# A change to a kernel

A Trainium2 kernel in Tile for eight cores. Each change is traced through the code before it is run; then its result is given, and at the end why.

## The inputs

From the reference program:

~~~python
D_MODEL = 1024
BATCH = 1
SEQ = 512
DEPTH = 2
HEAD_DIM = 64
ROPE_THETA = 10000.0
NORM_EPS = 1e-6
PLE_DIM = 256
BLOCK = 128
A_HEADS = 8
IDX_HEADS = 8
IDX_DIM = 64
TOPK_MAX = 256
B_HEADS = 8
B_KV_HEADS = 2
B_WINDOW = 128
C_HEADS = 8
C_PATTERNS = ((128, 1), (512, 4), (2048, 16))
D_HEADS = 4
D_QK_DIM = 64
D_V_DIM = 128
A_WIDTH = A_HEADS * HEAD_DIM
B_WIDTH = B_HEADS * HEAD_DIM
C_WIDTH = C_HEADS * HEAD_DIM
D_WIDTH = D_HEADS * D_V_DIM
EVEN_SPLITS = (A_WIDTH, HEAD_DIM, HEAD_DIM, IDX_HEADS * IDX_DIM, IDX_DIM, IDX_HEADS, A_WIDTH,
               B_WIDTH, B_KV_HEADS * HEAD_DIM, B_KV_HEADS * HEAD_DIM, B_WIDTH)
ODD_SPLITS = (C_WIDTH, C_WIDTH, C_WIDTH, C_WIDTH,
              D_HEADS * 2 * D_QK_DIM, D_HEADS * 2 * D_QK_DIM, D_WIDTH, D_WIDTH)
kernel_name = 'hybrid_dsa_swa_dilated_diff_trunk'
~~~

The reference program's inputs, by name, type and shape, before any split over the cores:

~~~text
x: bfloat16 [1, 512, 1024]
p: bfloat16 [2, 1, 512, 256]
norm_gain: bfloat16 [2, 1024]
w_in_even: bfloat16 [1, 1024, 3016]
w_out_even: bfloat16 [1, 1024, 1024]
a_q_gain: bfloat16 [1, 64]
a_k_gain: bfloat16 [1, 64]
idx_k_gain: bfloat16 [1, 64]
b_q_gain: bfloat16 [1, 64]
b_k_gain: bfloat16 [1, 64]
b_sinks: bfloat16 [1, 8]
w_in_odd: bfloat16 [1, 1024, 4096]
w_out_odd: bfloat16 [1, 1024, 1024]
c_q_gain: bfloat16 [1, 64]
c_k_gain: bfloat16 [1, 64]
d_q_gain: bfloat16 [1, 64]
d_k_gain: bfloat16 [1, 64]
d_lambda_q1: bfloat16 [1, 64]
d_lambda_k1: bfloat16 [1, 64]
d_lambda_q2: bfloat16 [1, 64]
d_lambda_k2: bfloat16 [1, 64]
d_subln_gain: bfloat16 [1, 128]
ple_norm_gain: bfloat16 [2, 1024]
w_ple_gate: bfloat16 [2, 1024, 1024]
w_ple_proj: bfloat16 [2, 256, 1024]
~~~

## The kernel

This version passes the check below. Parts that the changes do not touch are left out, as marked.

~~~python
import math
import numpy as np
import concourse.bass as bass
from concourse import mybir
NCORE = 8
SEQ = 512
TOK = 64
EPS = 1e-6
NEG = -1e30
NIT = 9
WARM_TOPK = 2
LAMBDA_INIT = 0.8 - 0.6 * math.exp(-0.3)
# ... lines 13 to 24 left out
def _core_tables():
    cos, sin = _rope_tables()
    small = np.zeros((NCORE, 128, 133 + NIT), np.float32)
# ... lines 28 to 44 left out
def _shared_tables():
    cos, sin = _rope_tables()
    bias = np.zeros((128, 1024), np.float32)
# ... lines 48 to 65 left out
def kernel(tc, ins, outs):
    nc = tc.nc
    F32, BF, H = mybir.dt.float32, mybir.dt.bfloat16, mybir.dt.float16
    ACT = mybir.ActivationFunctionType
    OP = mybir.AluOpType
    X = mybir.AxisListType.X
    V, S, G, T = nc.vector, nc.scalar, nc.gpsimd, nc.tensor
    groups = [list(range(NCORE))]
    pid_sp = nc.sync.partition_id()
# ... lines 75 to 84 left out
        np.concatenate([ident_np, fold_np, np.ones((128, 128), np.float32)], 1), name="c_misc"
# ... lines 86 to 90 left out
    with es:
        es.enter_context(tc.manual_schedule())
        cp = es.enter_context(tc.sbuf_pool(name="const", bufs=1))
        wp = es.enter_context(tc.sbuf_pool(name="work", bufs=2))
        pz = es.enter_context(tc.psum_pool(name="pz", bufs=2))
# ... lines 96 to 98 left out
        def ct(shape, dt, name, tag=None):
            return cp.tile(shape, dt, name=name, tag=tag or name)
        banks = [po.tile([128, 2, 256], F32, name=f"bank{i}") for i in range(2)]
        turn = [0]
# ... lines 103 to 109 stand in the diff
        xv = ins["x"][0]
        nc.sync.dma_start(out=xt[0:64, :], in_=xv)
# ... lines 112 to 119 stand in the diff
                eng.dma_start(out=g6[:, i, :], in_=ins[nm][0].partition_broadcast(128))
        we = ins["w_in_even"][0].rearrange("(c p) n -> p c n", p=128)
        def wload(ap, n, name, tag=None):
            t = ct([128, ap.shape[1], n], BF, name, tag)
# ... lines 124 to 128 left out
        nc.sync.dma_start(out=xt[64:128, :], in_=xv)
        gload(nc.scalar, [(1, "a_k_gain"), (2, "idx_k_gain"), (4, "b_k_gain")])
        small = ct([128, 133 + NIT], F32, "small")
        nc.sync.dma_start(out=small[:], in_=small_d[bass.ds(pid_sp * 128, 128), :])
        wiq = wload(we[:, :, 640:1152], 512, "wiq")
# ... lines 134 to 136 left out
        nc.sync.dma_start(out=big[:], in_=big_d[bass.ds(pid_sp * 128, 128), :])
        gload(nc.sync, [(0, "a_q_gain"), (3, "b_q_gain")])
        sink = ct([128, 8], BF, "sink")
        nc.sync.dma_start(out=sink[:], in_=ins["b_sinks"][0].partition_broadcast(128))
        wbq = wload(we[:, :, 1736:2248], 512, "wbq")
        lamv = ct([128, 4, 64], BF, "lamv")
        subg = ct([128, 1], BF, "subg")
        pin = ct([64, 2, 256], BF, "pin")
        waq = ct([128, 8, 512], BF, "waq")
        wgt = ct([128, 8, 2, 512], BF, "wgt")
# ... lines 147 to 153 stand in the diff
        def wg_load(i):
            wgate[i] = wload(ins["w_ple_gate"][i].rearrange("(c p) n -> p c n", p=128), 1024, f"wg{i}", ("wg0", "woe")[i])
        def wp_load(i):
            wproj[i] = wload(ins["w_ple_proj"][i].rearrange("(c p) n -> p c n", p=128), 1024, f"wp{i}", ("wp0", "w2")[i])
        def loads_b():
            nc.sync.dma_start(out=waq[:], in_=we[:, :, 0:512])
            nc.sync.dma_start(out=wgt[:, :, 1, :], in_=we[:, :, 2504:3016])
            nc.sync.dma_start(out=wgt[:, :, 0, :], in_=we[:, :, 1224:1736])
            nc.sync.dma_start(out=pin[:], in_=ins["p"].rearrange("d b t n -> t (d b) n"))
            nc.sync.dma_start(out=rope1[:].rearrange("p a t d -> p (a t d)"), in_=rope_d[:])
            gload(nc.sync, [(5, "c_q_gain"), (6, "d_q_gain"), (7, "c_k_gain"), (8, "d_k_gain")])
            later["woe"] = wload(ins["w_out_even"][0].rearrange("(c p) n -> p c n", p=128), 1024, "woe")
            wg_load(0)
            wp_load(0)
# ... lines 168 to 176 stand in the diff
            later["wdg"] = wload(wod[:, :, 3584:4096], 512, "wdg", "wbq")
            wp_load(1)
            later["woo"] = wload(ins["w_out_odd"][0].rearrange("(c p) n -> p c n", p=128), 1024, "woo", "wgt")
        epsc = ct([128, 1], F32, "epsc")
        G.memset(epsc[:], EPS)
        onesb = ct([128, 128], BF, "onesb")
        G.memset(onesb[:], 1.0)
        vb = ct([64, 10, 128], H, "vb")
# ... lines 185 to 190 stand in the diff
        fold = misc[:, 128:256]
        ones32 = misc[:, 256:384]
        def warm(n, rhs, dst):
            for _ in range(n):
                T.matmul(dst, lhsT=identh[0 : rhs.shape[0], :] if rhs.dtype == H else identb[0 : rhs.shape[0], :], rhs=rhs, start=True, stop=True)
        def rsqrt(out, v, scale=1.0, bias=None, newton=False):
            ln = wp.tile(list(out.shape), F32, name="ln", tag="ln%d" % out.shape[1])
            S.activation(ln[:], v, ACT.Ln, scale=scale, bias=0.0 if bias is None else bias)
            S.activation(out, ln[:], ACT.Exp, scale=-0.5)
            if newton:
                V.scalar_tensor_tensor(ln[:], out, -0.5, out, OP.mult, OP.mult)
                V.tensor_tensor(ln[:], ln[:], v, OP.mult)
                V.scalar_tensor_tensor(out, ln[:], 1.5, out, OP.add, OP.mult)
        def bc(ap, n):
            return ap.unsqueeze(1).to_broadcast([ap.shape[0], n, ap.shape[1]])
        ptx = pt.tile([128, 8, 64], BF, name="ptx", tag="pt")
        for c in range(8):
            T.transpose(ptx[:, c, :], xt[0:64, c * 128 : (c + 1) * 128], identb[0:64, 0:64])
# ... lines 209 to 215 stand in the diff
        V.tensor_copy(gT[:].rearrange("p a c -> p (a c)"), ptg[:])
        xg = wp.tile([128, 8, 64], F32, name="xg", tag="f512", bufs=1)
        hhi = ct([128, 8, 64], H, "hhi")
        hlo = ct([128, 8, 64], H, "hlo")
        V.tensor_tensor(xg[:], ptx[:], gT[:, 0, :].unsqueeze(2).to_broadcast([128, 8, 64]), OP.mult)
        V.tensor_copy(hhi[:], xg[:])
        V.tensor_tensor(hlo[:], xg[:], hhi[:], OP.subtract)
        sqj = wp.tile([128, 1024], BF, name="sqj", tag="P")
        ssx = ct([128, 1], F32, "ssx")
        S.activation(sqj[:], xt[:], ACT.Square, accum_out=ssx[:])
        ms = ct([128, 1], F32, "ms")
        V.tensor_scalar(ms[:], ssx[:], 1.0 / 1024, EPS, OP.mult, OP.add)
        ep = ct([128, 1], F32, "ep")
        V.tensor_scalar(ep[:], ms[:], EPS, None, OP.mult)
# ... lines 230 to 234 left out
        G.tensor_copy(tk[0][0:64, 0, :], g6[0:64, 1, :])
        G.tensor_copy(tk[0][64:128, 0, :], g6[64:128, 2, :])
        G.tensor_copy(tk[0][:, 1, :], g6[:, 4, :])
        G.tensor_tensor(tk[1][:, :, 0:32], bc(sinr[:, 0:32], 2), tk[0][:, :, 32:64], OP.mult)
        G.tensor_tensor(tk[1][:, :, 32:64], bc(sinr[:, 32:64], 2), tk[0][:, :, 0:32], OP.mult)
        G.tensor_tensor(tk[0][:], tk[0][:], bc(cosr, 2), OP.mult)
        hl = (hhi, hlo)
        def proj(out_fn, rhs_fn):
            for c in range(8):
                for i in range(2):
                    for hf in range(2):
                        T.matmul(
                            out_fn(hf),
                            lhsT=hl[i][:, c, :],
                            rhs=rhs_fn(hf, c),
# ... lines 250 to 261 stand in the diff
            E.tensor_tensor(t1, z, cg, OP.mult)
            E.tensor_tensor(t2[:, :, 0:32], z[:, :, 32:64], sg[:, :, 0:32], OP.mult)
            E.tensor_tensor(t2[:, :, 32:64], z[:, :, 0:32], sg[:, :, 32:64], OP.mult)
            E.tensor_tensor(t1, t1, t2[:], OP.add)
        def qtrans(q, name):
            qT = ct([128, 2, 4, 128], H, name + "T")
            for f in range(2):
                tp = pt.tile([128, 4, 128], H, name="tpq", tag="pt")
                for j in range(4):
                    T.transpose(tp[:, j, :], q[:, j, f * 64 : f * 64 + 128], identh[:])
                (S.copy if f else V.tensor_copy)(qT[:, f], tp[:])
            return qT
        zk = pz.tile([128, 512], F32, name="zk", tag="z")
        proj(lambda hf: zk[hf * 64 : hf * 64 + 64, 0:64], lambda hf, c: (wik if hf else wkv)[:, c, 0:64])
        proj(
# ... lines 277 to 281 left out
        for off, n, w, wo in ((0, 64, wkv, 64), (64, 128, w2, 128)):
# ... lines 283 to 293 left out
        V.tensor_reduce(ssk[:], sqk[:], X, OP.add)
        V.tensor_scalar(ssk[:], ssk[:], 1.0 / 64, ep[:], OP.mult, OP.add)
        rsk = wp.tile([128, 2], F32, name="rsk", tag="rsk", bufs=1)
        lnk = wp.tile([128, 2], F32, name="lnk", tag="lnk", bufs=1)
        S.activation(lnk[:], ssk[:], ACT.Ln)
        S.activation(rsk[:], lnk[:], ACT.Exp, scale=-0.5)
        V.tensor_tensor(t2k[:, :, 0:32], zk3[:, :, 32:64], tk[1][:, :, 0:32], OP.mult)
        V.tensor_tensor(t2k[:, :, 32:64], zk3[:, :, 0:32], tk[1][:, :, 32:64], OP.mult)
        V.tensor_tensor(t1k[:], t1k[:], t2k[:], OP.add)
        V.scalar_tensor_tensor(lnk[:], rsk[:], -0.5, rsk[:], OP.mult, OP.mult)
        V.tensor_tensor(lnk[:], lnk[:], ssk[:], OP.mult)
        V.scalar_tensor_tensor(rsk[:], lnk[:], 1.5, rsk[:], OP.add, OP.mult)
        V.tensor_tensor(t1k[:], t1k[:], rsk[:].unsqueeze(2).to_broadcast([128, 2, 64]), OP.mult)
        kq = wp.tile([128, 2, 128], H, name="kq", tag="kq", bufs=1)
        V.tensor_copy(kq[:, :, 0:64], t1k[:])
# ... lines 309 to 318 stand in the diff
        kdst = kTa[:, 2:10].rearrange("p r a t -> p r (a t)")
        with tc.collective(replica_groups=groups, shared_outs=[va[:], vb[:, 2:10], kdst], sems=3) as cc:
            r1, r2, r3 = cc.sems
# ... lines 322 to 324 left out
            G.tensor_copy(waq[0:1, 0, 0:1], kTo[0:1, 0:1])
# ... lines 326 to 329 left out
        t1i = wp.tile([128, 4, 64], F32, name="t1i", tag="t1")
        rope_to(V, t1i[:], ziq, bc(cosr, 4), bc(sinr, 4), 4)
        iqh = wp.tile([128, 4, 192], H, name="iqh", tag="qhl")
# ... lines 333 to 340 stand in the diff
            S.copy(zs_[:], z)
            sq = wp.tile([128, 4, 64], F32, name="sq" + name, tag="sq")
            S.activation(sq[:], z, ACT.Square)
            return zs_, sq
        def q_stat(sq, name):
            ss = wp.tile([128, 4], F32, name="ss", tag="ss")
            V.tensor_reduce(ss[:], sq[:], X, OP.add)
            rs = ct([128, 4], F32, "rs" + name)
            rsqrt(rs[:], ss[:], scale=1.0 / 64, bias=ep[:])
            return rs
        def q_tab(gi, name):
            tb = ct([128, 64], F32, name + "c"), ct([128, 64], F32, name + "s")
            G.tensor_tensor(tb[0][:], cosr, g6[:, gi, :], OP.mult)
            G.tensor_tensor(tb[1][:, 0:32], sinr[:, 0:32], g6[:, gi, 32:64], OP.mult)
            G.tensor_tensor(tb[1][:, 32:64], sinr[:, 32:64], g6[:, gi, 0:32], OP.mult)
            return tb
        def q_rope(zs_, tb, rs):
            t1 = wp.tile([128, 4, 64], F32, name="t1q", tag="t1")
            rope_to(G, t1[:], zs_[:], bc(tb[0][:], 4), bc(tb[1][:], 4), 4)
            G.tensor_tensor(t1[:], t1[:], rs[:].unsqueeze(2).to_broadcast([128, 4, 64]), OP.mult)
            return t1
        def q_hl(t1, name):
            q = wp.tile([128, 4, 192], H, name=name + "h", tag="qhl")
            S.copy(q[:, :, 0:64], t1[:])
            S.copy(q[:, :, 128:192], t1[:])
# ... lines 366 to 378 stand in the diff
                T.matmul(sc[:], lhsT=iqT[:, f, j, :], rhs=ikA, start=(f == 0), stop=(f == 1))
# ... lines 380 to 399 stand in the diff
        G.tensor_tensor(mxs[:], small[:, 133 : 133 + NIT], mx[:].to_broadcast([128, NIT]), OP.mult)
        def sigmoid(out, z, scale=1.0, E=V):
            E.tensor_scalar(z, z, -40.0 / scale, None, OP.max)
            S.activation(out, z, ACT.Exp, scale=-scale)
            S.activation(out, out, ACT.Ln, bias=1.0)
            S.activation(out, out, ACT.Exp, scale=-1.0)
        def gate_mm(w, rhs):
            zg = oh("zg")
            for j in range(4):
# ... lines 409 to 417 stand in the diff
        def silu_b(zz, zc, name, tag=None):
            sg = ct([128, 4, 64], F32, name, tag)
            S.activation(sg[:], zc[:], ACT.Exp, scale=-1.0)
            S.activation(sg[:], sg[:], ACT.Ln, bias=1.0)
            S.activation(sg[:], sg[:], ACT.Exp, scale=-1.0)
            G.tensor_tensor(sg[:], sg[:], zz[:], OP.mult)
            return sg
        def softmax_rows(sp, bias, n, init, perm=None, tg=""):
            sm = wp.tile([128, n], F32, name="sm", tag="sm" + tg)
            m = wp.tile([128, 1], F32, name="m", tag="m")
            V.tensor_tensor_reduce(sm[:], sp, bias, 0.125, init, OP.add, OP.max, m[:])
            nm = wp.tile([128, 1], F32, name="nm", tag="nm")
            V.tensor_scalar(nm[:], m[:], -1.0, None, OP.mult)
            P = wp.tile([128, n], H, name="P", tag="P" + tg)
# ... lines 432 to 442 left out
        st = {}
        def b_scores(j):
            sc = ps.tile([128, 512], F32, name="scb", tag="s")
            for f in range(2):
                T.matmul(sc[:, 0:192], lhsT=st["bqT"][:, f, j, :], rhs=st["kw"][:, :, j // 2, :], start=(f == 0), stop=(f == 1))
            st["sc", j] = sc
        def b_max(j):
            st["sm", j] = softmax_rows(st["sc", j][:, 0:192], big[:, 512:704], 192, sinkf[:, j : j + 1])
        def b_exp(j):
            softmax_exp(st["sm", j])
            st["es", j] = wp.tile([128, 1], F32, name="es_", tag="es_")
            S.activation(st["es", j][:], sinkf[:, j : j + 1], ACT.Exp, bias=st["sm", j][1][:])
        def b_scale(j):
            den = st["sm", j][3]
            V.tensor_tensor(den[:], den[:], st["es", j][:], OP.add)
            scale_rows(st["sm", j][2], den)
        def b_tr(j):
            tp = pt.tile([64, 3, 128], H, name="tpb", tag="pt")
            for s in range(3):
                T.transpose(tp[:, s, :], st["sm", j][2][:, s * 64 : s * 64 + 64], identh[:])
            st["tp", j] = tp
        def b_cp(j):
            st["PT", j] = wp.tile([64, 3, 128], H, name="PTb", tag="PTb")
            S.copy(st["PT", j][:], st["tp", j][:])
        def b_pv(j):
            for hf in range(2):
                for s in range(3):
                    T.matmul(
                        st["oB"][hf * 64 : hf * 64 + 64, j, :],
                        lhsT=st["vw"][:, s, (j // 2) * 64 : (j // 2) * 64 + 64],
                        rhs=st["PT", j][:, s, hf * 64 : hf * 64 + 64],
                        start=(s == 0),
                        stop=(s == 2),
                    )
# ... lines 477 to 492 stand in the diff
                tp = pt.tile([128, 4, 128], H, name="tpq", tag="pt")
                for j in range(4):
                    T.transpose(tp[:, j, :], q[:, j, f * 64 : f * 64 + 128], identh[:])
                st[name, f] = tp
        def qtr_cp(name):
            V.tensor_copy(st[name][:, 0], st[name, 0][:])
            S.copy(st[name][:, 1], st[name, 1][:])
        sinkf = ct([128, 4], F32, "sinkf")
        for hf in range(2):
            G.tensor_copy(
                sinkf[hf * 64 : hf * 64 + 64, :],
                sink[hf * 64 : hf * 64 + 64, :].rearrange("p (j e) -> p e j", e=2)[:, hf],
# ... lines 505 to 561 stand in the diff
            u1 = wp.tile([128, 1], BF, name="u1", tag="u1")
            S.activation(junk2[:], zs[:], ACT.Sign, scale=-1.0, bias=md[:, 1:2], accum_out=ca[:])
# ... lines 564 to 581 stand in the diff
        V.scalar_tensor_tensor(lo[:], mx[:], -5e-7, md[:, 2:3], OP.mult, OP.add)
        mlo = ct([128, 512], BF, "mlo")
        mhi = ct([128, 512], BF, "mhi")
        need = ct([128, 1], F32, "need")
# ... lines 586 to 601 stand in the diff
        aqT = st["aqT"]
        oA = oh("oA")
        perm = ("p (r j i) -> p j r i", "p (j r i) -> p j r i", dict(r=8, j=4))
        def a_scores(j):
            sc = ps.tile([128, 512], F32, name="sca", tag="s")
            for f in range(2):
                T.matmul(sc[:], lhsT=aqT[:, f, j, :], rhs=akA, start=(f == 0), stop=(f == 1))
            return sc
        def a_tr(P):
            tp = pt.tile([128, 4, 128], H, name="tpa", tag="pt")
            for s in range(4):
                T.transpose(tp[:, s, :], P[:, s * 128 : s * 128 + 128], identh[:])
            return tp
        def a_cp(j, tp):
            PT = wp.tile([128, 4, 128], H, name="PT", tag="PT")
# ... lines 617 to 650 left out
        b_scale(2)
        t2_ = a_tr(m2[2])
        a_pv(1, p1)
        b_max(3)
        b_exp(3)
        p2 = a_cp(2, t2_)
        b_tr(2)
# ... lines 658 to 660 left out
        b_scale(3)
        b_cp(2)
        p3 = a_cp(3, t3_)
# ... lines 664 to 694 stand in the diff
            for c in range(8):
                T.matmul(pss[:], lhsT=onesb[:], rhs=sqs[c // 4][:, c % 4, :], start=(c == 0), stop=(c == 7))
            return pss
        def mm4(w, rhs, nk, h, name, k0=0, o=None):
            o = oh(name)
            for n in range(4):
                for kc in range(nk):
                    nn = h * 4 + n
                    T.matmul(o[:, n, :], lhsT=w[:, kc, nn * 128 : (nn + 1) * 128], rhs=rhs(kc), start=(kc == 0), stop=(kc == nk - 1))
            return o
        def square_half(src, name):
            sq = wp.tile([128, 4, 64], BF, name=name, tag="sqh")
            S.activation(sq[:], src, ACT.Square)
            return sq
        def post(i, xin, yt, wo, name, x2):
# ... lines 710 to 713 left out
            for h in range(2):
                V.tensor_tensor(x1[:, HALF[h], :], os_[h][:], xin[:, HALF[h], :], OP.add)
                sqs.append(square_half(x1[:, HALF[h], :], name + "sq"))
                V.scalar_tensor_tensor(
                    hg[:, HALF[h], :], x1[:, HALF[h], :], 1.0 / 32,
                    gT[:, 2 + i, HALF[h]].unsqueeze(2).to_broadcast([128, 4, 64]), OP.mult, OP.mult,
# ... lines 720 to 723 left out
            rsqrt(r[:], pss[:], scale=1.0 / 1024, bias=epsc[:])
            zgs = [mm4(wgate[i], lambda kc: hg[:, kc, :], 8, h, name + "z") for h in range(2)]
            zr = [None, None]
            th = [None, None]
            for h in range(2):
                zr[h] = wp.tile([128, 4, 64], F32, name="zr", tag="zz")
# ... lines 730 to 741 stand in the diff
                yield h
        x2 = ct([128, 8, 64], F32, "x2")
        h1 = ct([128, 8, 64], H, "h1")
        sq2 = []
        for h in post(0, xT[:], yT, later["woe"], "l0", x2[:]):
            V.tensor_tensor(h1[:, HALF[h], :], x2[:, HALF[h], :], gT[:, 1, HALF[h]].unsqueeze(2).to_broadcast([128, 4, 64]), OP.mult)
# ... lines 748 to 750 left out
        V.tensor_scalar(v1[:], pss1[:], 1.0 / 1024, EPS, OP.mult, OP.add)
        hA = ct([128, 8, 512], H, "hA", "wiq")
        vrow = ct([16, 8, 64], F32, "vrow")
        hd = [hA[:, HALF[h], :].rearrange("p c (r t) -> p c r t", r=8) for h in range(2)]
# ... lines 755 to 762 left out
        wg_load(1)
        r1 = ct([128, 64], F32, "r1")
        rsqrt(r1[:], v1[:])
# ... lines 766 to 773 stand in the diff
            V.tensor_tensor_reduce(lj[:], lamv[:, 2 * i, :], lamv[:, 2 * i + 1, :], 1.0, 0.0, OP.mult, OP.add, ls[:, i : i + 1])
        le = ct([128, 2], F32, "le")
        S.activation(le[:], ls[:], ACT.Exp)
        nlam = ct([128, 1], F32, "nlam")
# ... lines 778 to 790 stand in the diff
        for t in range(4):
            T.matmul(pv1[:, t : t + 1], lhsT=vr2[:, t * 128 : t * 128 + 128], rhs=ones32[0:1, 0:1], start=True, stop=True)
        vcol = ct([128, 4], F32, "vcol")
        V.tensor_copy(vcol[:], pv1[:])
        ep1 = ct([128, 4], F32, "ep1")
# ... lines 796 to 808 stand in the diff
            zq = z1[t][:, 0:256].rearrange("p (s d) -> p s d", d=64)
            sq = wp.tile([128, 4, 64], F32, name="sq1", tag="sq")
            S.activation(sq[:], zq, ACT.Square)
            t1 = wp.tile([128, 4, 64], F32, name="t1", tag="t1")
            t2 = wp.tile([128, 4, 64], F32, name="t2", tag="t2")
            V.tensor_tensor(t1[:], zq, t1c[:, t], OP.mult)
            ss = wp.tile([128, 4], F32, name="ss", tag="ss")
            V.tensor_reduce(ss[:], sq[:], X, OP.add)
            rs = wp.tile([128, 4], F32, name="rs", tag="rs")
            rsqrt(rs[:], ss[:], scale=1.0 / 64, bias=ep1[:, t : t + 1])
# ... lines 819 to 827 stand in the diff
            qk = wp.tile([128, 4, 64], H, name="qk", tag="qk")
            V.tensor_tensor(qk[:], t1[:], rs[:].unsqueeze(2).to_broadcast([128, 4, 64]), OP.mult)
            tp = pt.tile([128, 2, 128], H, name="tp1", tag="pt")
            for s in range(2):
                T.transpose(tp[:, s, :], qk[:, 2 * s : 2 * s + 2, :].rearrange("p a d -> p (a d)"), identh[:])
            V.tensor_copy(qT1[:, t, :], tp[:, 0, :])
            S.copy(kT1[:, t, :], tp[:, 1, :])
        ast = {}
        def at_scores(t, hd_):
            n = (t + 1) * 128
            sc = ps.tile([128, 512], F32, name="sc1", tag="s")
            T.matmul(
                sc[:, 0:n],
                lhsT=qT1[hd_ * 64 : hd_ * 64 + 64, t, :],
# ... lines 842 to 845 left out
            ast["sc", t, hd_] = sc
        def at_soft(t, hd_):
            n = (t + 1) * 128
            b0 = hd_ * 512 + 512 - n
            ast["sm", t, hd_] = softmax_rows(ast["sc", t, hd_][:, 0:n], bias1[:, b0 : b0 + n], n, -3e38, tg="A")
            softmax_exp(ast["sm", t, hd_])
        def at_scale(t, hd_):
            sm_ = ast["sm", t, hd_]
            scale_rows(sm_[2], sm_[3])
            tp = pt.tile([128, 4, 128], H, name="tpp", tag="pt")
            for s in range(t + 1):
                T.transpose(tp[:, s, :], sm_[2][:, s * 128 : (s + 1) * 128], identh[:])
            ast["tp", t, hd_] = tp
        def at_cp(t, hd_):
# ... lines 860 to 876 stand in the diff
        at_soft(0, 0)
        at_soft(0, 1)
        n_front(2)
        zmm(3)
# ... lines 881 to 886 left out
        n_back(2)
# ... lines 888 to 913 left out
        at_scale(3, 0)
        at_cp(3, 0)
        at_scale(3, 1)
# ... lines 917 to 922 stand in the diff
        with tc.collective(replica_groups=groups, shared_outs=[a2o], sems=1) as cc:
            (recv,) = cc.sems
            cc.remote_dma_broadcast_einops(a2o, a2i, remote_sem=recv, rearrange="R p S f -> S p R f")
            cc.wait_inc(recv, 16, acquire=[a2o])
        y1 = ct([128, 8, 64], H, "y1", "yT")
        rc = a2r[:].rearrange("p (j e) a t -> p e a j t", e=2)
        od = wp.tile([128, 4, 64], F32, name="od", tag="t1")
        V.scalar_tensor_tensor(od[:], rc[:, 1, 1], nlam[:], rc[:, 0, 1], OP.mult, OP.add)
        sqd = wp.tile([128, 4, 64], BF, name="sqd", tag="sqh")
        S.activation(sqd[:], od[:], ACT.Square)
        pd = ps.tile([128, 256], F32, name="pd", tag="s")
        T.matmul(pd[:], lhsT=onesb[:], rhs=sqd[:].rearrange("p h t -> p (h t)"), start=True, stop=True)
        oc = wp.tile([128, 4, 64], F32, name="oc", tag="t2")
        V.tensor_tensor(oc[:], rc[:, 0, 0], rc[:, 1, 0], OP.add)
# ... lines 937 to 958 left out
~~~

## The check

Each version is built for the chip and then run in the instruction-level simulator with its race detector on. The run must end, and the outputs must be finite and agree with the reference within bounds. A version can fail by a data race, a semaphore race, a deadlock, NaN or inf, wrong values, a read of memory that it has not written, or a refusal by the build. The simulator fills memory that was never written with NaN and refuses most reads of bytes that still belong to an earlier tile. Tile gives a tile its slot at its first write; tiles of one tag take their slots in the order in which the code first writes them, while other ready work may be reordered; a deadlock over slots is found when the kernel is built.

## Change 1, to the kernel above

~~~diff
--- before.py
+++ after.py
@@ -103,7 +103,7 @@
         def oh(name, shape=(128, 4, 64)):
             i = turn[0] % 4
             turn[0] += 1
-            ap = banks[i // 2][0 : shape[0], i % 2, 0 : int(np.prod(shape[1:]))]
+            ap = banks[i % 2][0 : shape[0], i // 2, 0 : int(np.prod(shape[1:]))]
             return ap.rearrange("p (a b) -> p a b", b=shape[2]) if len(shape) == 3 else ap
         S.preload_act_table_set("natural_log_exp_and_others")
         xt = ct([128, 1024], BF, "xt")
@@ -112,8 +112,8 @@
         identb = ct([128, 128], BF, "identb")
         nc.scalar.dma_start(out=identb[:], in_=identb_d[:])
         gains = ct([32, 128], BF, "gains")
-        nc.scalar.dma_start(out=gains[0:16, :], in_=ins["norm_gain"].rearrange("d (c p) -> (d c) p", p=128))
-        nc.scalar.dma_start(out=gains[16:32, :], in_=ins["ple_norm_gain"].rearrange("d (c p) -> (d c) p", p=128))
+        nc.sync.dma_start(out=gains[0:16, :], in_=ins["norm_gain"].rearrange("d (c p) -> (d c) p", p=128))
+        nc.sync.dma_start(out=gains[16:32, :], in_=ins["ple_norm_gain"].rearrange("d (c p) -> (d c) p", p=128))
         g6 = ct([128, 11, 64], BF, "g6")
         def gload(eng, lst):
             for i, nm in lst:
@@ -147,7 +147,7 @@
         wgate = [None, None]
         wproj = [None, None]
         wod = ins["w_in_odd"][0].rearrange("(c p) n -> p c n", p=128)
-        w5 = ct([128, 8, 448], BF, "w5")
+        w5 = ct([128, 8, 512], BF, "w5")
         bias1 = ct([128, 1024], F32, "bias1")
         rope1 = ct([128, 2, 4, 64], F32, "rope1")
         later = {}
@@ -168,9 +168,13 @@
             for i, nm in enumerate(["d_lambda_q1", "d_lambda_k1", "d_lambda_q2", "d_lambda_k2"]):
                 nc.sync.dma_start(out=lamv[:, i, :], in_=ins[nm][0].partition_broadcast(128))
             nc.sync.dma_start(out=subg[:], in_=ins["d_subln_gain"][0].unsqueeze(1))
-            for i, off in enumerate([0, 2048, 512, 2560, 1024]):
+            for i, off in enumerate([0, 2048, 512, 2560]):
                 nc.sync.dma_start(out=w5[:, :, i * 64 : i * 64 + 64], in_=wod[:, :, bass.ds(pid_sp * 64 + off, 64)])
-            nc.sync.dma_start(out=w5[:, :, 320:448], in_=wod[:, :, bass.ds((pid_sp // 2) * 128 + 3072, 128)])
+            nc.sync.dma_start(
+                out=w5[:, :, bass.ds((pid_sp % 2) * 64 + 256, 64)],
+                in_=wod[:, :, bass.ds(pid_sp * 64 + 1024, 64)],
+            )
+            nc.sync.dma_start(out=w5[:, :, 384:512], in_=wod[:, :, bass.ds((pid_sp // 2) * 128 + 3072, 128)])
             nc.sync.dma_start(out=bias1[:], in_=bias_d[:])
         def loads_c():
             later["wcg"] = wload(wod[:, :, 1536:2048], 512, "wcg", "waq")
@@ -185,6 +189,7 @@
         kTa = ct([128, 10, 4, 64], H, "kTa")
         G.memset(vb[:, 0:2], 0.0)
         G.memset(kTa[:, 0:2], 0.0)
+        G.memset(w5[:, :, 256:384], 0.0)
         identh = ct([128, 128], H, "identh")
         V.tensor_copy(identh[:], identb[:])
         foldb = ct([128, 128], BF, "foldb")
@@ -209,7 +214,7 @@
         ptg = pt.tile([128, 32], BF, name="ptg", tag="pt")
         T.transpose(ptg[:], gains[:], identb[0:32, 0:32])
         scr = ps.tile([128, 512], F32, name="scr", tag="s")
-        warm(9, xt[0:64, 0:512], scr[:])
+        warm(5, identb[:].unsqueeze(1).to_broadcast([128, 4, 128]), scr[:])
         xT = ct([128, 8, 64], F32, "xT")
         S.copy(xT[:], ptx[:])
         gT = ct([128, 4, 8], F32, "gT")
@@ -250,12 +255,18 @@
                             start=(c == 0 and i == 0),
                             stop=(c == 7 and i == 1),
                         )
-        def qproj(w, name):
-            z = pz.tile([128, 512], F32, name="z" + name, tag="z")
-            proj(
-                lambda hf: z[hf * 64 : hf * 64 + 64, 0:256],
-                lambda hf, c: w[:, c, 0:512].rearrange("p (j e d) -> p e j d", e=2, d=64)[:, hf],
-            )
+        def qpart(z, w, c0, c1):
+            for c in range(c0, c1):
+                for i in range(2):
+                    for hf in range(2):
+                        T.matmul(
+                            z[hf * 64 : hf * 64 + 64, 0:256],
+                            lhsT=hl[i][:, c, :],
+                            rhs=w[:, c, :].rearrange("p (j e d) -> p e j d", e=2, d=64)[:, hf],
+                            start=(c == 0 and i == 0),
+                            stop=(c == 7 and i == 1),
+                        )
+        def heads(z):
             return z[:, 0:256].rearrange("p (s d) -> p s d", d=64)
         def rope_to(E, t1, z, cg, sg, nh):
             t2 = wp.tile([128, nh, 64], F32, name="t2", tag="t2")
@@ -309,10 +320,13 @@
         V.tensor_tensor(kq[:, :, 64:128], t1k[:], kq[:, :, 0:64], OP.subtract)
         vo = ct([64, 192], H, "vo")
         S.activation(vo[:], zv[0:64, 0:192], ACT.Copy, scale=rx[0:64, :])
-        ziq = qproj(wiq, "iq")
+        ziqt = pz.tile([128, 512], F32, name="ziq", tag="z")
+        qpart(ziqt, wiq, 0, 5)
         ptk = pt.tile([128, 2, 128], H, name="ptk", tag="pt")
         for s in range(2):
             T.transpose(ptk[:, s, :], kq[:, s, :], identh[:])
+        qpart(ziqt, wiq, 5, 8)
+        ziq = heads(ziqt)
         kTo = ct([128, 256], H, "kTo")
         V.tensor_copy(kTo[:], ptk[:].rearrange("p s t -> p (s t)"))
         va = ct([128, 4, 64], H, "va")
@@ -333,8 +347,9 @@
         V.tensor_copy(iqh[:, :, 0:64], t1i[:])
         S.copy(iqh[:, :, 128:192], t1i[:])
         V.tensor_tensor(iqh[:, :, 64:128], t1i[:], iqh[:, :, 0:64], OP.subtract)
-        zbq = qproj(wbq, "bq")
-        iqT = qtrans(iqh, "iq")
+        zbqt = pz.tile([128, 512], F32, name="zbq", tag="z")
+        qpart(zbqt, wbq, 0, 8)
+        zbq = heads(zbqt)
         V.tensor_copy(foldb[:], fold)
         def q_pre(z, name):
             zs_ = ct([128, 4, 64], F32, "zsb" + name)
@@ -366,13 +381,17 @@
             G.tensor_tensor(q[:, :, 64:128], t1[:], q[:, :, 0:64], OP.subtract)
             return q
         zsb, sqb_ = q_pre(zbq, "b")
-        rsb = q_stat(sqb_, "b")
         tbq = q_tab(3, "tbq")
         taq = q_tab(0, "taq")
+        iqT = qtrans(iqh, "iq")
+        ssb = wp.tile([128, 4], F32, name="ssb", tag="ss")
+        V.tensor_reduce(ssb[:], sqb_[:], X, OP.add)
+        rsb = ct([128, 4], F32, "rsb")
         ikA = kTa[:, 2:10, 1, :]
         akA = kTa[:, 2:10, 0, :]
         acc = ct([128, 512], F32, "acc")
-        t1b = q_rope(zsb, tbq, rsb)
+        t1b = wp.tile([128, 4, 64], F32, name="t1q", tag="t1")
+        rope_to(G, t1b[:], zsb[:], bc(tbq[0][:], 4), bc(tbq[1][:], 4), 4)
         for j in range(4):
             sc = ps.tile([128, 512], F32, name="sc", tag="s")
             for f in range(2):
@@ -380,20 +399,25 @@
             rl = wp.tile([128, 512], F32, name="rl", tag="sm")
             S.activation(rl[:], sc[:], ACT.Relu)
             if j == 0:
+                rsqrt(rsb[:], ssb[:], scale=1.0 / 64, bias=ep[:])
+                G.tensor_tensor(t1b[:], t1b[:], rsb[:].unsqueeze(2).to_broadcast([128, 4, 64]), OP.mult)
+            if j == 0:
                 V.tensor_scalar(acc[:], rl[:], iw[:, 0:1], None, OP.mult)
             else:
                 V.scalar_tensor_tensor(acc[:], rl[:], iw[:, j : j + 1], acc[:], OP.mult, OP.add)
         bqh = q_hl(t1b, "bq")
         am = ct([128, 1], F32, "am")
         V.tensor_reduce(am[:], acc[:], X, OP.max, apply_absolute_value=True)
+        wsc = pz.tile([128, 512], F32, name="wsc", tag="z")
+        warm(6, identb[:].unsqueeze(1).to_broadcast([128, 4, 128]), wsc[:])
         scf = ps.tile([128, 512], F32, name="scf", tag="s")
         T.matmul(scf[:], lhsT=fold, rhs=acc[:], start=True, stop=True)
         pm = oh("pm", (128, 1))
         T.matmul(pm[:], lhsT=fold, rhs=am[:], start=True, stop=True)
+        mx = ct([128, 1], F32, "mx")
+        V.tensor_scalar(mx[:], pm[:], 1.0001, 1e-30, OP.mult, OP.add)
         zs = ct([128, 512], F32, "zs")
         V.tensor_tensor(zs[:], scf[:], big[:, 0:512], OP.add)
-        mx = ct([128, 1], F32, "mx")
-        V.tensor_scalar(mx[:], pm[:], 1.0001, 1e-30, OP.mult, OP.add)
         ktm = ct([128, 3], F32, "ktm")
         V.tensor_scalar(ktm[:], small[:, 130:133], mx[:], None, OP.mult)
         mxs = ct([128, NIT], F32, "mxs")
@@ -409,9 +433,12 @@
                 for c in range(8):
                     T.matmul(zg[:, j, :], lhsT=w[:, c, j * 128 : (j + 1) * 128], rhs=rhs[:, c, :], start=(c == 0), stop=(c == 7))
             return zg
-        def silu_a(zp, scale_bc):
+        def silu(zp, name, tag=None, scale_bc=None):
             zz = wp.tile([128, 4, 64], F32, name="zz", tag="zz")
-            V.tensor_tensor(zz[:], zp, scale_bc, OP.mult)
+            if scale_bc is None:
+                S.copy(zz[:], zp)
+            else:
+                V.tensor_tensor(zz[:], zp, scale_bc, OP.mult)
             zc = wp.tile([128, 4, 64], F32, name="zc", tag="zc")
             G.tensor_scalar(zc[:], zz[:], -40.0, None, OP.max)
             return zz, zc
@@ -477,16 +504,7 @@
         def aq_part(c0):
             if c0 == 0:
                 st["zaq"] = pz.tile([128, 512], F32, name="zaq", tag="z")
-            for c in (c0, c0 + 1):
-                for i in range(2):
-                    for hf in range(2):
-                        T.matmul(
-                            st["zaq"][hf * 64 : hf * 64 + 64, 0:256],
-                            lhsT=hl[i][:, c, :],
-                            rhs=waq[:, c, :].rearrange("p (j e d) -> p e j d", e=2, d=64)[:, hf],
-                            start=(c == 0 and i == 0),
-                            stop=(c == 7 and i == 1),
-                        )
+            qpart(st["zaq"], waq, c0, c0 + 2)
         def qtr_mm(q, name):
             st[name] = ct([128, 2, 4, 128], H, name)
             for f in range(2):
@@ -505,57 +523,78 @@
             )
         rdiag = ct([64, 64], F32, "rdiag")
         G.tensor_scalar(rdiag[:], misc[0:64, 0:64], rx[0:64, :], None, OP.mult)
+        t1c = ct([128, 4, 4, 64], F32, "t1c")
+        t1s = ct([128, 4, 4, 64], F32, "t1s")
+        def tables1(kd):
+            gg = g6[:, 5 + kd, :]
+            G.tensor_tensor(t1c[:, :, kd, :], rope1[:, 0], bc(gg, 4), OP.mult)
+            G.tensor_tensor(t1s[:, :, kd, 0:32], rope1[:, 1, :, 0:32], bc(gg[:, 32:64], 4), OP.mult)
+            G.tensor_tensor(t1s[:, :, kd, 32:64], rope1[:, 1, :, 32:64], bc(gg[:, 0:32], 4), OP.mult)
         def slot(k):
             if k == 0:
                 st["kw"] = ct([128, 3, 2, 64], H, "kw")
                 V.tensor_copy(st["kw"][:], kTa[:, bass.ds(pid_v, 3), 2:4, :])
+                st["prx"] = oh("prx", (128, 64))
+                T.matmul(st["prx"][:], lhsT=ones32[0:64, :], rhs=rdiag[:], start=True, stop=True)
                 qtr_mm(bqh, "bqT")
                 aq_part(0)
+                st["rxb"] = ct([128, 64], F32, "rxb")
+                S.copy(st["rxb"][:], st["prx"][:])
+                st["hn"] = ct([128, 8, 64], H, "hn")
+                G.tensor_tensor(st["hn"][:], xg[:], bc(st["rxb"][:], 8), OP.mult)
             elif k == 1:
                 qtr_cp("bqT")
                 aq_part(2)
-                st["prx"] = oh("prx", (128, 64))
-                T.matmul(st["prx"][:], lhsT=ones32[0:64, :], rhs=rdiag[:], start=True, stop=True)
+                tables1(0)
+                tables1(1)
             elif k == 2:
+                st["oB"] = oh("oB")
                 b_scores(0)
                 aq_part(4)
                 st["vw"] = ct([64, 3, 128], H, "vw")
                 V.tensor_copy(st["vw"][:], vb[:, bass.ds(pid_v, 3), :])
-                st["rxb"] = ct([128, 64], F32, "rxb")
-                S.copy(st["rxb"][:], st["prx"][:])
-                st["oB"] = oh("oB")
             elif k == 3:
                 b_max(0)
                 b_scores(1)
                 aq_part(6)
             elif k == 4:
+                st["zsa"], st["sqa"] = q_pre(heads(st["zaq"]), "a")
+                st["t1a"] = wp.tile([128, 4, 64], F32, name="t1q", tag="t1")
+                rope_to(G, st["t1a"][:], st["zsa"][:], bc(taq[0][:], 4), bc(taq[1][:], 4), 4)
+                b_max(1)
+                st["zgb"] = gate_mm(wgt[:, :, 1], st["hn"])
+            elif k == 5:
                 b_exp(0)
-                b_max(1)
-            elif k == 5:
+                st["ssa"] = wp.tile([128, 4], F32, name="ssa", tag="ss")
+                V.tensor_reduce(st["ssa"][:], st["sqa"][:], X, OP.add)
+                st["zga"] = gate_mm(wgt[:, :, 0], st["hn"])
+            elif k == 6:
                 b_exp(1)
+                st["rsa"] = ct([128, 4], F32, "rsa")
+                rsqrt(st["rsa"][:], st["ssa"][:], scale=1.0 / 64, bias=ep[:])
+                G.tensor_tensor(st["t1a"][:], st["t1a"][:], st["rsa"][:].unsqueeze(2).to_broadcast([128, 4, 64]), OP.mult)
                 b_scale(0)
-            elif k == 6:
-                st["zsa"], st["sqa"] = q_pre(st["zaq"][:, 0:256].rearrange("p (s d) -> p s d", d=64), "a")
-                b_scale(1)
-                b_tr(0)
                 b_scores(2)
             elif k == 7:
+                st["gb"] = silu(st["zgb"][:], "sgb")
+                b_tr(0)
+                b_scale(1)
+                b_scores(3)
+            elif k == 8:
                 b_cp(0)
-                st["rsa"] = q_stat(st["sqa"], "a")
                 b_tr(1)
-                b_scores(3)
-                st["t1a"] = q_rope(st["zsa"], taq, st["rsa"])
-            elif k == 8:
-                b_cp(1)
                 b_max(2)
-                b_pv(0)
+                st["ga"] = silu(st["zga"][:], "sga")
         ktab = ktm[:]
         junk = ct([128, 512], BF, "junk")
         junk2 = ct([128, 512], BF, "junk2")
         md = wp.tile([128, 3], F32, name="md", tag="md")
         V.tensor_scalar(md[:], ktab, 2.0 / 5, mx[:], OP.mult, OP.subtract)
         w = 2.0
+        fst = pz.tile([128, 512], F32, name="fst", tag="z")
         for k in range(NIT):
+            if k == 6:
+                wsc2 = pz.tile([128, 512], F32, name="wsc2", tag="z")
             cd = wp.tile([128, 1], F32, name="cd", tag="cd")
             ca = wp.tile([128, 1], F32, name="ca", tag="ca")
             u0 = wp.tile([128, 1], BF, name="u0", tag="u0")
@@ -564,18 +603,17 @@
             V.tensor_scalar(junk[:], zs[:], md[:, 0:1], 0.0, OP.is_lt, OP.add, accum_out=cd[:])
             V.tensor_scalar(u1[:], ca[:], 256.0, None, OP.is_le)
             V.tensor_scalar(u0[:], cd[:], 384.5, None, OP.is_le)
-            fs = pz.tile([128, 512], F32, name="fs", tag="z")
-            T.matmul(fs[:, 0:1], lhsT=foldb[:], rhs=u1[:], start=True, stop=False)
-            T.matmul(fs[:, 0:1], lhsT=foldb[:], rhs=u0[:], start=False, stop=True)
+            fs = fst[:, k : k + 1]
+            T.matmul(fs, lhsT=foldb[:], rhs=u1[:], start=True, stop=False)
+            T.matmul(fs, lhsT=foldb[:], rhs=u0[:], start=False, stop=True)
             bs = wp.tile([128, 3], F32, name="bs", tag="bs")
             V.scalar_tensor_tensor(bs[:], ktab, -4.0 * w / 25, md[:], OP.mult, OP.add)
             slot(k)
-            if k > 2:
-                warm(WARM_TOPK, wiq[:, 0, 0:511], fs[:, 1:512])
+            if k > 5:
+                warm(WARM_TOPK, wiq[:, 0, 0:512], wsc2[:])
             md = wp.tile([128, 3], F32, name="md", tag="md")
-            V.scalar_tensor_tensor(md[:], fs[:, 0:1].to_broadcast([128, 3]), mxs[:, k : k + 1], bs[:], OP.mult, OP.add)
+            V.scalar_tensor_tensor(md[:], fs.to_broadcast([128, 3]), mxs[:, k : k + 1], bs[:], OP.mult, OP.add)
             w = w / 5
-        b_exp(2)
         lo = ct([128, 1], F32, "lo")
         hi = ct([128, 1], F32, "hi")
         V.scalar_tensor_tensor(hi[:], mx[:], w + 5e-7, md[:, 2:3], OP.mult, OP.add)
@@ -586,16 +624,22 @@
         V.tensor_scalar(mhi[:], zs[:], hi[:], 0.0, OP.is_gt, OP.add, accum_out=need[:])
         V.tensor_scalar(mlo[:], zs[:], lo[:], None, OP.is_ge)
         aqh = q_hl(st["t1a"], "aq")
+        b_cp(1)
+        b_exp(2)
         V.tensor_scalar(need[:], need[:], -1.0, 128.0, OP.mult, OP.add)
         pre = ct([128, 512], F32, "pre", "acc")
         V.tensor_tensor_scan(pre[:], mlo[:], mhi[:], 0.0, OP.add, OP.subtract)
+        b_pv(0)
         b_pv(1)
-        scr2 = pz.tile([128, 512], F32, name="scr2", tag="z")
-        warm(3, wiq[:, 0, 0:512], scr2[:])
+        warm(2, wiq[:, 0, 0:512], wsc2[:])
         qtr_mm(aqh, "aqT")
+        warm(8, wiq[:, 0, 0:512], wsc2[:])
+        for f in range(2):
+            S.copy(st["aqT"][:, f], st["aqT", f][:])
+        sgb = silu_b(*st["gb"], "sgb")
+        sga = silu_b(*st["ga"], "sga")
         selb = ct([128, 512], BF, "selb", "junk")
         V.scalar_tensor_tensor(selb[:], pre[:], need[:], mlo[:], OP.is_le, OP.mult)
-        qtr_cp("aqT")
         V.tensor_tensor(selb[:], selb[:], mhi[:], OP.max)
         abias = ct([128, 512], F32, "abias", "zs")
         V.tensor_scalar(abias[:], selb[:], -1.0, -NEG, OP.add, OP.mult)
@@ -664,31 +708,17 @@
         b_tr(3)
         b_pv(2)
         a_pv(3, p3)
-        zgb = gate_mm(wgt[:, :, 1], hhi)
-        zga = gate_mm(wgt[:, :, 0], hhi)
         b_cp(3)
         b_pv(3)
         ptp = pt.tile([128, 4, 64], BF, name="ptp", tag="pt")
         for d in range(2):
             for c in range(2):
                 T.transpose(ptp[:, d * 2 + c, :], pin[:, d, c * 128 : (c + 1) * 128], identb[0:64, 0:64])
-        rxb4 = st["rxb"][:].unsqueeze(1).to_broadcast([128, 4, 64])
-        zzb, zcb = silu_a(zgb[:], rxb4)
-        zza, zca = silu_a(zga[:], rxb4)
-        sgb = silu_b(zzb, zcb, "sgb")
-        sga = silu_b(zza, zca, "sga")
         V.tensor_tensor(yT[:, 4:8, :], sgb[:], st["oB"][:], OP.mult)
         V.tensor_tensor(yT[:, 0:4, :], sga[:], oA[:], OP.mult)
         pT = ct([128, 4, 64], BF, "pT")
         S.copy(pT[:], ptp[:])
         loads_c()
-        t1c = ct([128, 4, 4, 64], F32, "t1c")
-        t1s = ct([128, 4, 4, 64], F32, "t1s")
-        for kd in range(4):
-            gg = g6[:, 5 + kd, :]
-            G.tensor_tensor(t1c[:, :, kd, :], rope1[:, 0], bc(gg, 4), OP.mult)
-            G.tensor_tensor(t1s[:, :, kd, 0:32], rope1[:, 1, :, 0:32], bc(gg[:, 32:64], 4), OP.mult)
-            G.tensor_tensor(t1s[:, :, kd, 32:64], rope1[:, 1, :, 32:64], bc(gg[:, 0:32], 4), OP.mult)
         HALF = (slice(0, 4), slice(4, 8))
         def colsum(sqs):
             pss = ps.tile([128, 64], F32, name="pss", tag="s")
@@ -730,12 +760,8 @@
                 V.tensor_tensor(zr[h][:], zgs[h][:], bc(r[:], 4), OP.mult)
                 V.tensor_scalar(zr[h][:], zr[h][:], -40.0 / 32, None, OP.max)
                 th[h] = wp.tile([128, 4, 64], F32, name="thp", tag="zc")
-            for h in range(2):
-                S.activation(th[h][:], zr[h][:], ACT.Exp, scale=-32.0)
-            for h in range(2):
-                S.activation(th[h][:], th[h][:], ACT.Ln, bias=1.0)
-            for h in range(2):
-                S.activation(th[h][:], th[h][:], ACT.Exp, scale=-1.0)
+            for h, i_ in ((0, 0), (0, 1), (1, 0), (0, 2), (1, 1), (1, 2)):
+                S.activation(th[h][:], (zr if i_ == 0 else th)[h][:], (ACT.Exp, ACT.Ln, ACT.Exp)[i_], scale=(-32.0, 1.0, -1.0)[i_], bias=(0.0, 1.0, 0.0)[i_])
             for h in range(2):
                 V.tensor_tensor(th[h][:], th[h][:], pps[h][:], OP.mult)
                 V.tensor_tensor(x2[:, HALF[h], :], th[h][:], x1[:, HALF[h], :], OP.add)
@@ -766,8 +792,8 @@
         r14 = r1[:].unsqueeze(1).to_broadcast([128, 4, 64])
         zgc = gate_mm(later["wcg"], h1)
         zgd = gate_mm(later["wdg"], h1)
-        zzc, zcc = silu_a(zgc[:], r14)
-        zzd, zcd = silu_a(zgd[:], r14)
+        gc = silu(zgc[:], "sgc", scale_bc=r14)
+        gd = silu(zgd[:], "sgd", scale_bc=r14)
         lj = wp.tile([128, 64], F32, name="lj", tag="lj", bufs=1)
         ls = ct([128, 2], F32, "ls")
         for i in range(2):
@@ -778,13 +804,11 @@
         V.scalar_tensor_tensor(nlam[:], le[:, 1:2], -LAMBDA_INIT, le[:, 0:1], OP.add, OP.subtract)
         sub1 = ct([128, 1], F32, "sub1")
         V.tensor_scalar(sub1[:], subg[:], 1.0 - LAMBDA_INIT, None, OP.mult)
-        sgc = silu_b(zzc, zcc, "sgc", "mlo")
-        sgd = silu_b(zzd, zcd, "sgd", "mhi")
         z1 = {}
         def zmm(t):
             z1[t] = pz.tile([128, 512], F32, name="z1", tag="z")
             for c in range(8):
-                T.matmul(z1[t][:, 0:448], lhsT=hA[:, c, t * 128 : t * 128 + 128], rhs=w5[:, c, :], start=(c == 0), stop=(c == 7))
+                T.matmul(z1[t][:], lhsT=hA[:, c, t * 128 : t * 128 + 128], rhs=w5[:, c, :], start=(c == 0), stop=(c == 7))
         zmm(0)
         pv1 = ps.tile([128, 4], F32, name="pv1", tag="s")
         vr2 = vrow[0:1].rearrange("p r t -> p (r t)")
@@ -796,13 +820,9 @@
         V.tensor_scalar(ep1[:], vcol[:], EPS, None, OP.mult)
         rcol = ct([128, 4], F32, "rcol")
         rsqrt(rcol[:], vcol[:])
-        rpar = ct([128, 2, 4], F32, "rpar")
-        for e in range(2):
-            G.tensor_tensor(rpar[:, e, :], rcol[:], small[:, 128 + e : 129 + e].to_broadcast([128, 4]), OP.mult)
         qT1 = ct([128, 4, 128], H, "qT1", "zsbb")
         kT1 = ct([128, 4, 128], H, "kT1", "zsba")
-        vc = ct([128, 4, 128], H, "vc", "sgb")
-        vd = ct([128, 4, 128], H, "vd", "sga")
+        vcd = ct([128, 4, 256], H, "vcd", "aqT")
         a2 = ct([128, 8, 2, 64], H, "a2", "iqT")
         nst = {}
         def n_front(t):
@@ -819,9 +839,7 @@
             V.tensor_tensor(t2[:, :, 0:32], zq[:, :, 32:64], t1s[:, t, :, 0:32], OP.mult)
             V.tensor_tensor(t2[:, :, 32:64], zq[:, :, 0:32], t1s[:, t, :, 32:64], OP.mult)
             G.tensor_tensor(t1[:], t1[:], t2[:], OP.add)
-            S.activation(vc[:, t, 0:64], z1[t][:, 256:320], ACT.Copy, scale=rpar[:, 0, t : t + 1])
-            S.activation(vc[:, t, 64:128], z1[t][:, 256:320], ACT.Copy, scale=rpar[:, 1, t : t + 1])
-            S.activation(vd[:, t, :], z1[t][:, 320:448], ACT.Copy, scale=rcol[:, t : t + 1])
+            S.activation(vcd[:, t, :], z1[t][:, 256:512], ACT.Copy, scale=rcol[:, t : t + 1])
             nst[t] = (t1, rs)
         def n_back(t):
             t1, rs = nst[t]
@@ -860,17 +878,16 @@
             PT = wp.tile([128, 4, 128], H, name="PT1", tag="PT")
             (S.copy if hd_ else V.tensor_copy)(PT[:, 0 : t + 1, :], ast["tp", t, hd_][:, 0 : t + 1, :])
             o = oh("o1", (128, 128))
-            vt = vd if hd_ else vc
             for s in range(t + 1):
-                T.matmul(o[:], lhsT=vt[:, s, :], rhs=PT[:, s, :], start=(s == 0), stop=(s == t))
+                T.matmul(o[:], lhsT=vcd[:, s, hd_ * 128 : hd_ * 128 + 128], rhs=PT[:, s, :], start=(s == 0), stop=(s == t))
             ast["o", t, hd_] = o
         def at_out(t, hd_):
             (S.copy if hd_ else V.tensor_copy)(a2[:, 2 * t : 2 * t + 2, hd_, :], ast["o", t, hd_][:].rearrange("p (r t) -> p r t", t=64))
+        zmm(1)
         n_front(0)
-        zmm(1)
-        n_back(0)
         n_front(1)
         zmm(2)
+        n_back(0)
         at_scores(0, 0)
         at_scores(0, 1)
         n_back(1)
@@ -917,6 +934,8 @@
         at_cp(3, 1)
         at_out(3, 0)
         at_out(3, 1)
+        sgd = silu_b(*gd, "sgd", "mhi")
+        sgc = silu_b(*gc, "sgc", "mlo")
         a2r = ct([128, 8, 2, 64], H, "a2r", "bqT")
         a2i = a2[:].rearrange("p s a t -> p s (a t)")
         a2o = a2r[:].rearrange("p s a t -> p s (a t)")
~~~

### Trace

1. The hunks, in order.
 - `oh`: bank index becomes `i % 2`, half becomes `i // 2`.
 - The `gains` DMAs move from the scalar queue to sync.
 - `w5` grows from 448 to 512 columns. Its loads change: the C value slice lands at 256 or 320 by parity, and the D values land at 384:512. A memset clears 256:384.
 - The first `warm` reads `identb`.
 - `qproj` becomes `qpart` plus `heads`, and the iq projection is split around `ptk`.
 - `iqT`, the b statistics and the b rope are reordered. `wsc` (tag "z") is new, and `mx` moves ahead of `zs`.
 - `silu_a` becomes `silu`, with an optional scale.
 - `aq_part` calls `qpart`. `tables1` is new, and `slot` is rewritten with `hn`, the gates and `tables1`.
 - The loop uses `fst[:, k : k + 1]` and `wsc2`.
 - The tail after the loop moves; the old gate block and the old `t1c`/`t1s` block go.
 - Sigmoid steps in `post` interleave. `silu` is used for gc/gd, with `silu_b` late. `vc`, `vd` and `rpar` become `vcd` (tag "aqT"), and `n_front`/`n_back` move.

2. `oh`. Each bank tile is [128, 2, 256] F32, 2048 bytes, so one bank. Counting from the first printed call: pm (0) is bank 0 half 0, prx (1) bank 1 half 0, oB (2) bank 0 half 1, zgb (3) bank 1 half 1, zga (4) bank 0 half 0, oA (5) bank 1 half 0. Does zga destroy pm? pm's only printed reader is `mx`, before the loop. Does `start=True` in `b_pv` harm zga in the other half? The Trainium skill's PSUM page says that it clears bits, not data, and the zga groups end in slot 5, before `b_pv(0)` after the loop. The total is still six calls before `post`. Closed.

3. `w5`. The columns are 0:256 from four loads, 256:384 from `G.memset(w5[:, :, 256:384], 0.0)` plus a 64-wide load at `(pid_sp % 2) * 64 + 256`, and 384:512 from the last load. For an even core the load covers 256:320, for an odd core 320:384; the other half stays zero. That is the job `rpar` did, so one scale by `rcol` gives the same values. All 512 columns have a writer. The memset comes first in the code, and both touch columns within 256:384 of one tile, so the tracker orders them.

4. Tag "z", two slots. First writes run ziq, zbq, wsc, fst (k=0), zaq (slot 0), wsc2 (k=6). `fst` follows zbq, which `q_pre` has already read. zaq follows wsc, which has no reader. zaq's last reads are in `q_pre` in slot 4, so wsc2 at k=6 gets that slot while fst lives to k=8. No wait points backwards.

5. `fst`. At k=0 the pair of matmuls adds into column 0 (start, then stop); at k=5 column 5; at k=8 column 8. The start at k+1 clears the bank's bits but keeps earlier columns. `u1` at k+1 depends on `md`, which read column k, so no group is open at that moment. Vector reads and TensorE writes of this one tile are ordered by bank tracking.

6. `hn`, gates. `rxb` is copied from prx in slot 0 and `hn` written there before slot 4 reads it. `xg` (tag "f512", bufs=1) now lives until slot 0; a printed competitor for that tag does not exist, and the omitted lines cannot be checked. zz and zc have two buffers each: gb and ga occupy both until `silu_b` after the loop. GpSimd operands here (`zz`, `zc`, `xg`, `rxb`) are SBUF tiles. `S.copy(zz[:], zp)` takes PSUM on ScalarE, which is legal.

7. b pipeline. Tag "pt": the bqT pair is copied in slot 1, `b_tr(0)` in slot 7 is copied in slot 8, and `b_tr(1)` is copied after the loop before `qtr_mm(aqh, "aqT")`. Tags P, nm, sm: tile 2 of each follows the last reads of tile 0 (`b_exp(0)` in slot 5, `b_tr(0)` in slot 7). PTb holds tiles 0 and 1 until `b_pv(0)` and `b_pv(1)`. Tag "t1": t1i, t1b, t1a, with t1i finished before t1a is written in slot 4.

8. `t1c` and `t1s`, whose builder moved. The removed code ran `for kd in range(4):` and wrote `t1c[:, :, kd, :]` for kd = 0, 1, 2, 3. The new `tables1(kd)` writes one kd per call. Who calls it? Slot 1 has `tables1(0)` and `tables1(1)`. Are kd 2 and 3 written elsewhere? Slots 0 and 2 to 8 have no such call; neither does the tail after the loop, the hunk that removed the old block, `post`, or the `n_front` hunk. The name is new in this diff, so no unchanged line, printed or omitted, can call it. The assignment of the tiles also moved, and the old writer is gone whole.

9. Readers. `n_front(0)` runs `V.tensor_tensor(t1[:], zq, t1c[:, t], OP.mult)` with `zq` as [128, 4, 64], so `t1c[:, 0]` is taken for kd 0 to 3: 256 F32 elements per partition, of which 128 (kd 2 and 3) have no writer. `t2` reads `t1s[:, t, :, 0:32]` and `[..., 32:64]` over the same four kd. Can old bytes supply something harmless? `ct([128, 4, 4, 64], F32, "t1c")` has its own tag with bufs=1, so the region is never filled by a predecessor of that tag; NaN is what the simulator holds in it. The product goes into `t1`, then `qk`, where rows 2 and 3 are transposed into `kT1`, the keys of the second layer.

10. Remaining places. `vcd` is [128, 4, 256] H, 2048 bytes, equal to aqT's [128, 2, 4, 128] H, whose last printed reader `a_scores` is earlier. With z1 in two slots, `zmm(2)` takes z1[0], fully read by `n_front(0)`, and `zmm(3)` follows `n_front(1)`. The t1 and rs pairs for t = 0 and 1 are freed by `n_back(0)` and `n_back(1)` before `n_front(2)`. In `post` the interleave keeps Exp, Ln, Exp order per h. Known growth in the const pool is near 2 KiB (`hn`, `w5`); the total cannot be formed.

11. Weighing. Slots, banks and accumulation groups close on the printed lines. The fault in steps 8 and 9 is certain on every schedule: half of what `n_front(0)` reads of `t1c` and `t1s` has no writer anywhere. The read comes first. The forecast is failure by reading memory that was never written, with a NaN report as the nearest alternative.

Verdict before the run: it reads memory that it has not written, or goes out of bounds (chance of passing: 4 in 100).

### Result

The version read memory that it had not written, or went out of bounds.

~~~text
concourse.bass_interp.WorkerFailure: Worker process crashed during simulation: 1 (exit code 1), 2 (exit code 1), 3 (exit code 1), 4 (exit code 1), 5 (exit code 1), 6 (exit code 1), 7 (exit code 1), 8 (exit code 1)
Worker 1 raised RuntimeError: Attempt to read data for sbuf tensor t1c_577 (id: 89) accessed memory that's partially uninitialized
(The other workers' errors are in this exception's `raised`, and on stderr.)
~~~

## Trying a fix

Steps 8 and 9 already found this fault: tensor `t1c_577` is the `t1c` tile. Only kd 0 and 1 are written, 512 of 1,024 floats per partition. A repair must supply kd 2 and 3 in both `t1c` and `t1s`; slot 1 already builds their siblings.

~~~diff
--- before.py
+++ after.py
@@ -548,4 +548,6 @@
                 tables1(0)
                 tables1(1)
+                tables1(2)
+                tables1(3)
             elif k == 2:
                 st["oB"] = oh("oB")
~~~

Four calls write every kd of `t1c` and `t1s` before `n_front(0)`. Their gains, g6 rows 7 and 8, come with rows 5 and 6 in one `gload` of `loads_b`, so no new source is needed. Six more GpSimd instructions add no tile and no space. What remains is a fault the NaN read hid, in the late gates, `vcd` or the `w5` halves, or a slot deadlock on left-out lines; the printed lines show none. Chance of passing: 86 in 100.

The patched version passed the check.

The run confirms that the last two indices were all the check still lacked; the patched version was not run on a chip. The patch cures the fault, since real factors now reach every `kd`. It gives up no part of the change, but places six more GpSimd instructions in slot 1, ahead of the second-layer work that needs them. A later place before `n_front(0)` would also supply them. No other hunk was tested alone.

## Why change 1 failed

The deciding rule is that every element in the slice that a Vector instruction such as this `tensor_tensor` reads needs a writer before the read; it comes from the check's description. Before the change, the loop `for kd in range(4):` protected these lines, since it wrote all four indices ahead of `n_front`.

A chip would be harmed too, by the code: the factors for `kd` 2 and 3 would be whatever the SBUF held, and rows 2 and 3 of `qk` become `kT1`, so the scores would be wrong (not run).

The trace in hindsight. Steps 8 and 9 decided it, and their count of 128 unwritten elements out of 256 for `t1c[:, 0]` holds. Step 6's "a printed competitor for that tag does not exist" and the pool total in step 10 leave matters to left-out lines. The patched version keeps the whole change and passes, which settles the slot, bank and `w5` doubts for the simulator.

To carry over. When a loop that fills a table is replaced by a helper called once per index from scattered places, list the calls and check that they cover every index that the reader's slice spans.
